# A change to a kernel

A Trainium2 kernel in raw Bass. Each change is traced through the code before it is run; then its result is given, and at the end why.

## The inputs

From the reference program:

~~~python
D_MODEL = 1024
BATCH = 1
SEQ = 1024
DEPTH = 1
DEC_BATCH = 8
DEC_SEQ = 4
PAST_LEN = 1024
PAGE_SIZE = 128
N_HEADS = 8
HEAD_DIM = 64
N_KV_HEADS = 2
GROUP = N_HEADS // N_KV_HEADS
NSA_WIDTH = N_HEADS * HEAD_DIM
KV_WIDTH = N_KV_HEADS * HEAD_DIM
CMP_LEN = 32
CMP_STRIDE = 16
CMP_HIDDEN = 128
SLC_BLK = 64
TOP_N = 16
WINDOW = 512
Q_BLOCK = 128
ROPE_THETA = 10000.0
ATTN_SCALE = HEAD_DIM ** -0.5
FORCE_BONUS = 1e4
NEG_INF = -1e30
GMLP_WIDTH = 512
GMLP_GROUPS = 8
GMLP_GROUP_DIM = GMLP_WIDTH // GMLP_GROUPS
GMLP_CHUNK = 128
N_MEM = 256
CROSS_HEADS = 4
CROSS_HEAD_DIM = D_MODEL // CROSS_HEADS
CROSS_SCALE = CROSS_HEAD_DIM ** -0.5
D_FF = -(-8 * D_MODEL // (3 * 256)) * 256
NORM_EPS = 1e-6
IN_SIZES = (NSA_WIDTH, KV_WIDTH, KV_WIDTH, KV_WIDTH, KV_WIDTH, KV_WIDTH, KV_WIDTH, N_HEADS * 3,
            GMLP_WIDTH, GMLP_WIDTH, D_MODEL, D_MODEL)
IN_WIDTH = sum(IN_SIZES)
IN_SPLITS = tuple(sum(IN_SIZES[:i + 1]) for i in range(len(IN_SIZES) - 1))
~~~

The reference program's inputs, by name, type and shape:

~~~text
x_prompt: float32 [1, 1024, 1024]
x_sample: float32 [8, 4, 1024]
mem_prompt: float32 [1, 256, 1024]
cache_cmp_k: float32 [1, 80, 128, 2, 64]
cache_cmp_v: float32 [1, 80, 128, 2, 64]
cache_slc_k: float32 [1, 80, 128, 2, 64]
cache_slc_v: float32 [1, 80, 128, 2, 64]
page_table: int32 [8, 8]
state_win_k: float32 [1, 8, 512, 2, 64]
state_win_v: float32 [1, 8, 512, 2, 64]
cache_mem_k: float32 [1, 8, 256, 4, 256]
cache_mem_v: float32 [1, 8, 256, 4, 256]
g_mix: float32 [1, 1024]
w_in: float32 [1, 1024, 4376]
cmp_pe: float32 [1, 2, 32, 64]
cmp_w1: float32 [1, 2, 32, 64, 128]
cmp_w2: float32 [1, 2, 128, 64]
gmlp_ln_g: float32 [1, 512]
gmlp_ln_b: float32 [1, 512]
gmlp_ws: float32 [1, 8, 128, 128]
gmlp_bs: float32 [1, 8, 128]
w_branch_a: float32 [1, 512, 1024]
w_branch_b: float32 [1, 512, 1024]
w_out: float32 [1, 1024, 1024]
g_cross: float32 [1, 1024]
g_mem: float32 [1, 1024]
w_cq: float32 [1, 1024, 1024]
w_ck: float32 [1, 1024, 1024]
w_cv: float32 [1, 1024, 1024]
w_co: float32 [1, 1024, 1024]
g_ffn: float32 [1, 1024]
w_gate: float32 [1, 1024, 2816]
w_up: float32 [1, 1024, 2816]
w_down: float32 [1, 2816, 1024]
g_final: float32 [1024]
~~~

## The kernel

This version passes the check below. Parts that the changes do not touch are left out, as marked.

~~~python
from contextlib import ExitStack
import numpy as np
import concourse.bass as bass
from concourse import mybir
# ... lines 5 to 10 stand in the diff
D = 1024
KD = D // P
NP = 1024
NB = 8
NS = 4
TS = NB * NS
T = NP + TS
NT = NP // P
CH = 3
C = T // CH
HD = 64
G = 4
CMP = 63
SRC = NB + 1
PAIRS = 512
PAGES = 8
N_POOL = 80
WIN = 512
NM = 256
FF = 2816
KF = FF // P
EPS = 1e-6
NEG = -1e30
# ... lines 34 to 87 left out
class Chain:
    def __init__(self, eng, sem):
        self.eng, self.sem, self.n = eng, sem, 0
    def __call__(self, ins):
        self.n += 1
        ins.then_inc(self.sem, 1)
        self.eng.wait_ge(self.sem, self.n)
class Stream:
    def __init__(self, sem, name, tiles, sets, loads=1):
        self.tiles, self.sets, self.loads = tiles, sets, loads
        self.w_in = [sem(f"{name}_w{s}") for s in range(2)]
        self.done = sem(f"{name}_done")
        self.freed = sem(f"{name}_freed")
    def load(self, sp, copies):
        with sp.Fori(0, self.tiles // 2) as it:
            for s in range(2):
                sp.wait_ge(self.done, 6 * it + 3 * s + 3)
                for dst, src in copies(2 * it + s, s):
                    sp.dma_start(dst, src).then_inc(self.w_in[s], 16)
    def multiply(self, pe, groups):
        pe.sem_inc(self.done, 6)
        with pe.Fori(0, self.tiles // 2) as it:
            for s in range(2):
                pe.wait_ge(self.w_in[s], 16 * self.loads * it + 16 * self.loads)
                for c in range(CH):
                    pe.wait_ge(self.freed, 6 * it + 3 * s + c + 1)
                    for out, terms in groups((3 * s + c) % self.sets, s, c):
                        for j, (lhsT, rhs) in enumerate(terms):
                            last = pe.matmul(out, lhsT, rhs, start=j == 0, stop=j == len(terms) - 1)
                    last.then_inc(self.done, 1)
    def take(self, eng, use):
        eng.sem_inc(self.freed, self.sets)
        with eng.Fori(0, self.tiles // 2) as it:
            for s in range(2):
# ... lines 122 to 127 stand in the diff
    with ExitStack() as top, nc.allow_non_contiguous_dma(reason="small tables"):
        taken = []
        def sem(name):
            taken.append(nc.alloc_semaphore(name))
            return taken[-1]
        def clear_semaphores():
            nc.clear_and_free_semaphores(taken)
            nc.all_engine_barrier()
            taken.clear()
        def sb(ctx, name, shape, dt=F32):
            return ctx.enter_context(nc.sbuf_tensor(name, shape, dt))
# ... lines 139 to 185 stand in the diff
        tp = banks(ctx, 4)
        const_in, ones_set = sem("const_in"), sem("ones_set")
        x_in = [sem(f"x_in{s}") for s in range(3)]
        turned = [sem(f"x_turned{h}") for h in range(2)]
        taken = [sem(f"x_taken{h}") for h in range(2)]
        with nc.Block() as block:
            @block.sync
            def _(sp):
                sp.dma_start(ident[:], i["c_ident"]).then_inc(const_in, 16)
                sp.dma_start(xin[0:TS, 2, :], i["x_sample"].rearrange("b s d -> (b s) d")).then_inc(x_in[2], 16)
                with sp.Fori(0, NT // 2) as it:
                    for s in range(2):
                        sp.wait_ge(turned[1], 2 * it + s + 1)
                        sp.dma_start(xin[:, s, :], i["x_prompt"][0, bass.ds((2 * it + s) * P, P), :]).then_inc(x_in[s], 16)
            @block.gpsimd
            def _(pool):
                pool.memset(ones[:], 1.0).then_inc(ones_set, 1)
            def turn(pe, h, s, rows, src):
                for k in range(4):
                    last = pe.transpose(tp[2 * h + s][:, k * P:k * P + rows], src[:, (4 * h + k) * P:(4 * h + k + 1) * P],
                                        ident[0:rows, 0:rows])
                last.then_inc(turned[h], 1)
            @block.tensor
            def _(pe):
                pe.wait_ge(const_in, 16 * 6)
                pe.sem_inc(turned[0], 2)
                pe.sem_inc(turned[1], 2)
# ... lines 213 to 219 left out
                for h in range(2):
                    pe.wait_ge(taken[h], NT + 1)
                    turn(pe, h, 0, TS, xin[0:TS, 2, :])
            def take(eng, h, copy):
                eng.sem_inc(taken[h], 2)
# ... lines 225 to 229 left out
                eng.wait_ge(turned[h], NT + 3)
# ... lines 231 to 233 left out
            def _(act):
                for n, name in enumerate(("g_mix", "g_cross", "g_mem", "g_ffn")):
                    act.dma_start(gains[:, n, :], i[name][0].rearrange("(k p) -> p k", p=P)).then_inc(const_in, 16)
                act.dma_start(gains[:, 4, :], i["g_final"].rearrange("(k p) -> p k", p=P)).then_inc(const_in, 16)
                take(act, 0, act.copy)
            @block.vector
            def _(dve):
                take(dve, 1, dve.tensor_copy)
def norm(nc, name, sem, sb, banks, src, dst, width, chunks, gains, g, ones):
    n = width // chunks
    with ExitStack() as ctx:
        sq = sb(ctx, f"{name}_sq", [P, 2, KD, n])
        part = sb(ctx, f"{name}_part", [P, chunks, n])
        std = sb(ctx, f"{name}_std", [P, chunks, n])
        ps = banks(ctx, chunks)
        squared, summed, spread, rooted, chain = (sem(f"{name}_{x}") for x in ("squared", "summed", "spread", "rooted", "chain"))
        with nc.Block() as block:
            @block.scalar
            def _(act):
                for c in range(chunks):
                    if c >= 2:
                        act.wait_ge(summed, c - 1)
                    act.square(sq[:, c % 2], src[:, 0:KD, c * n:(c + 1) * n]).then_inc(squared, 1)
                for c in range(chunks):
                    act.wait_ge(chain, c + 1)
                    act.sqrt(std[:, c], std[:, c]).then_inc(rooted, 1)
            @block.tensor
            def _(pe):
                for c in range(chunks):
                    pe.wait_ge(summed, c + 1)
                    pe.matmul(ps[c][:, 0:n], ones[:], part[:, c], start=True, stop=True).then_inc(spread, 1)
            @block.vector
            def _(dve):
                for c in range(chunks):
                    dve.wait_ge(squared, c + 1)
                    dve.tensor_reduce(part[:, c], sq[:, c % 2].rearrange("p k t -> p t k"), X, ALU.add).then_inc(summed, 1)
                ch = Chain(dve, chain)
                for c in range(chunks):
                    dve.wait_ge(spread, c + 1)
                    ch(dve.tensor_scalar(std[:, c], ps[c][:, 0:n], 1.0 / D, EPS, ALU.mult, ALU.add))
                for c in range(chunks):
                    dve.wait_ge(rooted, c + 1)
                    ch(dve.reciprocal(part[:, c], std[:, c]))
# ... lines 277 to 282 stand in the diff
        slots = sb(ctx, "in_w", [P, 4, KD, P])
        ps = banks(ctx, 6)
        parts = [(Stream(sem, "q", 4, 6, loads=2), qk, ACT.Copy, 0), (Stream(sem, "kv", 6, 6), qk[:, 4:10], ACT.Copy, 2),
                 (Stream(sem, "uv", 8, 6), uv, ACT.Gelu_apprx_tanh, 0)]
        def q_load(n, s):
            return [(slots[:, s, :, HD * h:HD * h + HD], w[:, :, bass.ds(n * HD + G * HD * h, HD)]) for h in range(2)]
        with nc.Block() as block:
            @block.sync
            def _(sp):
                parts[0][0].load(sp, q_load)
                parts[1][0].load(sp, lambda n, s: [(slots[:, 2 + s], w[:, :, bass.ds(4 * P + n * P, P)])])
                sp.wait_ge(parts[0][0].done, 6 + 3 * 4)
                parts[2][0].load(sp, lambda n, s: [(slots[:, s], w[:, :, bass.ds(U_COL + n * P, P)])])
            @block.tensor
            def _(pe):
                for n, (st, _, _, slot) in enumerate(parts):
                    if n:
                        before = parts[n - 1][0]
                        pe.wait_ge(before.freed, before.sets + 3 * before.tiles)
                    st.multiply(pe, lambda b, s, c: [(ps[b][:, 0:C], [(slots[:, slot + s, k, :], hT[:, k, cols(c)]) for k in range(KD)])])
            @block.scalar
            def _(act):
                for st, dst, func, _ in parts:
                    st.take(act, lambda n, b, c: act.activation(dst[:, bass.ds(n, 1), cols(c)].rearrange("p a t -> p (a t)"),
                                                                ps[b][:, 0:C], func))
ROPED = (0, 1, 2, 3, 4, 6, 8)
def rope(nc, i, sem, sb, banks, qk):
    with ExitStack() as ctx:
# ... lines 311 to 314 left out
        ps = banks(ctx, 2)
        table_in, rotated, done, sin_done = sem("table_in"), sem("rotated"), sem("roped"), sem("rope_sin")
        cos_done = sem("rope_cos")
        units = [(tile, c) for tile in ROPED for c in range(CH)]
        with nc.Block() as block:
            @block.sync
            def _(sp):
                for dst, name in ((cos, "c_cos"), (sin, "c_sin"), (rot, "c_rot")):
                    sp.dma_start(dst[:], i[name]).then_inc(table_in, 16)
            @block.tensor
            def _(pe):
                pe.wait_ge(table_in, 48)
                for u, (tile, c) in enumerate(units):
                    if u >= 2:
                        pe.wait_ge(sin_done, u - 1)
                    pe.matmul(ps[u % 2][:, 0:C], rot[:], qk[:, tile, cols(c)], start=True, stop=True).then_inc(rotated, 1)
            @block.gpsimd
            def _(pool):
                pool.wait_ge(table_in, 48)
                for u, (tile, c) in enumerate(units):
                    if u >= 2:
                        pool.wait_ge(done, u - 1)
                    pool.tensor_tensor(t[:, u % 2, 1], qk[:, tile, cols(c)], cos[:, cols(c)], ALU.mult).then_inc(cos_done, 1)
# ... lines 338 to 349 left out
def rows_and_gmlp(nc, i, o, sem, sb, banks, hT, qk, uv, vtok, gates, ident):
    with ExitStack() as ctx:
# ... lines 352 to 367 left out
        ps = banks(ctx, 8)
        loaded, lane0, lane_in, ws_turned, ws_kept = sem("gm_loaded"), sem("lane0"), sem("lane_in"), sem("ws_turned"), sem("ws_kept")
        a_full, b_full, v_full, s_full = (sem(f"rw_{x}_full") for x in "abvs")
        copied, v_kept, v_rooted, var_ready, chain, vn_ready, s_used = (
# ... lines 372 to 376 left out
        after = []
# ... lines 378 to 382 left out
        def at(t):
            return slice(t * P, t * P + rows(t))
        with nc.Block() as block:
# ... lines 386 to 403 left out
            def _(pool):
# ... lines 405 to 408 left out
                for t in range(NT + 1):
# ... lines 410 to 412 left out
                    for n, name in enumerate(("cmp_k", "cmp_v", "slc_k", "slc_v", "win_k", "win_v")):
                        if t < NT:
                            if n >= 4 and t < 4:
                                continue
                            dst = o[f"new_{name}_p"][0, 0].rearrange(flat)
                            r0 = t * P - (WIN if n >= 4 else 0)
                            dst = dst[r0:r0 + P]
                        elif n < 4:
                            dst = o[f"new_{name}_s"][0].rearrange("b s h d -> (b s) (h d)")
                        else:
                            dst = o[f"new_{name}_s"][0, :, WIN - NS:WIN].rearrange("b s h d -> b s (h d)")
# ... lines 424 to 487 left out
            def _(dve):
                ch = Chain(dve, chain)
# ... lines 490 to 543 left out
        ps = banks(ctx, 8)
        loaded, table_in, chain = sem("cmp_loaded"), sem("cmp_table"), sem("cmp_chain")
# ... lines 546 to 548 left out
        summed, bias_sum, bias_kept, gelu_done, out_done = (sem(f"cmp_{x}") for x in ("summed", "bsum", "bias", "gelu", "out"))
        rest_kept = sem("cmp_rest")
        halves = [(0, 5), (5, SRC)]
# ... lines 552 to 571 left out
            def _(sp):
                sp.dma_start(table[:], i["page_table"].rearrange("(o b) j -> o (b j)", o=1)).then_inc(table_in, 16)
                for k in range(2):
                    sp.dma_start(w1[:, k], i["cmp_w1"][0, k].rearrange("(j a) d f -> (a d) j f", a=2)).then_inc(loaded, 16)
                    sp.dma_start(pe_in[:, k], i["cmp_pe"][0, k].rearrange("(j a) d -> (a d) j", a=2)).then_inc(loaded, 16)
                sp.dma_start(w2[:], i["cmp_w2"][0].rearrange("k f d -> f k d")).then_inc(loaded, 16)
                gather(sp, 0)
            @block.gpsimd
            def _(pool):
                gather(pool, 1)
# ... lines 582 to 664 left out
            def _(act):
                keep(act, 0, act.copy)
            @block.vector
            def _(dve):
                keep(dve, 1, dve.tensor_copy)
                dve.wait_ge(out_done, 2)
                for n in range(3):
                    b0, b1 = 4 * n, min(4 * n + 4, SRC)
                    dve.tensor_copy(cv[:, b0:b1, :].rearrange("p b c -> p (b c)"), ps[n][0:CMP, 0:(b1 - b0) * P])
# ... lines 674 to 688 left out
        ps = banks(ctx, 4)
# ... lines 690 to 693 left out
        pv, chain, out_turned, out_kept = sem("at_pv"), sem("at_chain"), sem("at_out_turned"), sem("at_out_kept")
        units = [(t, None, None, "cmp") if n < 0 else (t, n // 4, n // 2 % 2, ("sel", "win")[n % 2])
                 for t in range(NT) for n in range(-1, 16)]
# ... lines 697 to 713 left out
            def _(sp):
                for dst, name in ((diag, "c_diag"), (far, "c_far"), (seen, "c_seen"), (hidden, "c_hidden")):
                    sp.dma_start(dst[:], i[name]).then_inc(loaded, 16)
# ... lines 717 to 877 left out
def attend_sample(nc, i, o, sem, sb, banks, qk, uv, gates, ck, cv, oT, ident):
# ... lines 879 to 881 left out
    with ExitStack() as ctx:
# ... lines 883 to 905 left out
        chain, ready, expd, cmp_p, probs_ready, summed, small_mm = (sem(f"sa_{x}") for x in ("chain", "ready", "exp", "cmp_p", "probs", "summed", "mm"))
        small_kept = sem("sa_small_kept")
        per = 12 + 1 + 4
        def gather(eng, q):
            eng.wait_ge(table_in, 16)
            for grp in range(2):
                for v, (pool, state) in enumerate((("cache_slc_k", "state_win_k"), ("cache_slc_v", "state_win_v"))):
                    pages = i[pool][0].rearrange("g p h d -> g p (h d)")
                    for bb in range(4):
# ... lines 915 to 923 left out
                        with eng.Fori(0, PAGES // 2) as j:
                            at = eng.value_load(table[0:1, bass.ds(2 * j + (b * PAGES + q), 1)], min_val=0, max_val=N_POOL - 1)
# ... lines 926 to 929 left out
        with nc.Block() as block:
            @block.sync
            def _(sp):
                sp.dma_start(table[:], i["page_table"].rearrange("(o b) j -> o (b j)", o=1)).then_inc(table_in, 16)
                for dst, name in ((same, "c_same"), (shared, "c_shared"), (new, "c_new"), (old, "c_old"), (row_of, "c_row_of"),
                                  (hg, "c_hg"), (block_no, "c_block")):
                    src = i[name].rearrange("p x j -> p (x j)") if name == "c_hg" else i[name]
# ... lines 937 to 941 left out
            def _(pool):
                pool.memset(q_rows[:], 0.0).then_inc(zeroed, 1)
                gather(pool, 1)
# ... lines 945 to 948 left out
            def _(pe):
# ... lines 950 to 954 left out
                def turn_keys(b):
                    grp, bb = b // 4, b % 4
                    load = 8 * grp + bb
# ... lines 958 to 985 left out
                for grp in range(2):
# ... lines 987 to 1010 left out
                    for b in range(b0, b0 + 4):
                        load = 8 * grp + 4 + b % 4
# ... lines 1013 to 1015 left out
                        terms = [(v[:, j], pT[:, j, r]) for j in range(12)]
# ... lines 1017 to 1021 left out
            def keep(eng, copy, which, grp, ns):
                for n in ns:
# ... lines 1024 to 1027 left out
                    src = tp[n % 2]
# ... lines 1029 to 1056 left out
            def _(dve):
                ch = Chain(dve, chain)
# ... lines 1059 to 1064 left out
                for grp in range(2):
# ... lines 1066 to 1097 left out
                    dve.tensor_scalar(probs[:, PW:PC], probs[:, PW:PC], one[:, 11:12], small[:, 1, 2:3], ALU.mult, ALU.mult).then_inc(probs_ready, 1)
# ... lines 1099 to 1104 left out
def merge(nc, i, sem, sb, banks, hT, oT, uv, qk):
# ... lines 1106 to 1108 left out
    with ExitStack() as ctx:
        slots = sb(ctx, "mg_w", [P, 2, 24, P])
        free = uv[:, 4:8, :].rearrange("p a t -> p (a t)")
        sg = free[:, 0:4 * C].rearrange("p (b m t) -> p b m t", b=2, m=2)
        prod = free[:, 4 * C:8 * C].rearrange("p (b m t) -> p b m t", b=2, m=2)
        ps = banks(ctx, 8)
        st = Stream(sem, "mg", 8, 2, loads=5)
        gated, chain = sem("mg_gated"), sem("mg_chain")
        with nc.Block() as block:
            @block.sync
            def _(sp):
                st.load(sp, lambda n, s: [
                    (slots[:, s, 0:8], w[:, :, bass.ds(GA_COL + n * P, P)]),
                    (slots[:, s, 8:16], w[:, :, bass.ds(GB_COL + n * P, P)]),
                    (slots[0:HD, s, 16:20], wa[0, :, :, bass.ds(n * P, P)]),
                    (slots[HD:P, s, 16:20], wa[1, :, :, bass.ds(n * P, P)]),
                    (slots[:, s, 20:24], wb[:, :, bass.ds(n * P, P)])])
            @block.tensor
            def _(pe):
                st.multiply(pe, lambda b, s, c: [
                    (ps[4 * b][:, 0:C], [(slots[:, s, k], hT[:, k, cols(c)]) for k in range(8)]),
                    (ps[4 * b + 1][:, 0:C], [(slots[:, s, 8 + k], hT[:, k, cols(c)]) for k in range(8)]),
                    (ps[4 * b + 2][:, 0:C], [(slots[:, s, 16 + k], oT[:, k, cols(c)]) for k in range(4)]),
                    (ps[4 * b + 3][:, 0:C], [(slots[:, s, 20 + k], uv[:, k, cols(c)]) for k in range(4)])])
            @block.scalar
            def _(act):
                with act.Fori(0, 4) as it:
                    for j in range(6):
                        act.wait_ge(st.done, 6 * it + j + 7)
                        act.wait_ge(chain, 18 * it + 3 * j + 3)
                        for m in range(2):
                            last = act.activation(sg[:, j % 2, m], ps[4 * (j % 2) + m][:, 0:C], ACT.Sigmoid)
                        last.then_inc(gated, 1)
            @block.vector
            def _(dve):
                dve.sem_inc(st.freed, 2)
                dve.sem_inc(chain, 6)
                with dve.Fori(0, 4) as it:
                    for j in range(6):
                        b = j % 2
                        dve.wait_ge(gated, 6 * it + j + 1)
                        dve.wait_ge(chain, 18 * it + 3 * j + 3)
                        dve.tensor_tensor(prod[:, b, 0], sg[:, b, 0], ps[4 * b + 2][:, 0:C], ALU.mult).then_inc(chain, 1)
                        dve.tensor_tensor(prod[:, b, 1], sg[:, b, 1], ps[4 * b + 3][:, 0:C], ALU.mult).then_inc(chain, 1)
                        dve.wait_ge(chain, 18 * it + 3 * j + 8)
# ... lines 1154 to 1225 stand in the diff
        hmT = sb(outer, "hmT", [P, KD, NM])
        with ExitStack() as ctx:
            rows = sb(ctx, "mem_rows", [P, 2, D])
            tp = banks(ctx, 4)
            mem_in, turned = sem("mem_in"), sem("mem_turned")
            with nc.Block() as block:
                @block.sync
                def _(sp):
                    sp.dma_start(rows[:], i["mem_prompt"][0].rearrange("(m p) c -> p m c", p=P)).then_inc(mem_in, 16)
                @block.tensor
                def _(pe):
                    pe.wait_ge(mem_in, 16)
                    for m in range(2):
                        for h in range(2):
                            for k in range(4):
                                last = pe.transpose(tp[2 * m + h][:, k * P:(k + 1) * P], rows[:, m, (4 * h + k) * P:(4 * h + k + 1) * P], ident[:])
                            last.then_inc(turned, 1)
                @block.vector
                def _(dve):
                    for m in range(2):
                        for h in range(2):
                            dve.wait_ge(turned, 2 * m + h + 1)
                            dve.tensor_copy(memT[:, 4 * h:4 * h + 4, m * P:(m + 1) * P], tp[2 * m + h][:].rearrange("p (k c) -> p k c", k=4))
        norm(nc, "mem", sem, sb, banks, memT, hmT, NM, 1, gains, g, ones)
        with ExitStack() as ctx:
            slots = sb(ctx, "mem_w", [P, 2, KD, 512])
            rows = memT[:].rearrange("p k m -> p (k m)").rearrange("p (m c) -> p m c", m=2)
            ps = banks(ctx, 4)
            w_in = [sem(f"mem_w{s}") for s in range(2)]
            done, kept, turned, row_kept, stored = (sem(f"mkv_{x}") for x in ("done", "kept", "turned", "rows", "stored"))
            with nc.Block() as block:
                @block.sync
                def _(sp):
                    for n in range(4):
                        if n >= 2:
                            sp.wait_ge(done, (4, 8)[n - 2])
                        w = i[("w_ck", "w_cv")[n // 2]][0].rearrange("(k p) n -> p k n", p=P)
                        sp.dma_start(slots[:, n % 2], w[:, :, (n % 2) * 512:(n % 2) * 512 + 512]).then_inc(w_in[n % 2], 16)
                    for n, (src, name) in enumerate(((rows, "new_mem_k_p"), (mv, "new_mem_v_p"))):
                        sp.wait_ge(row_kept, 4 * n + 4)
                        sp.dma_start(o[name][0, 0].rearrange("(m p) h d -> p m (h d)", p=P), src[:]).then_inc(stored, 16)
                    sp.wait_ge(stored, 32)
                @block.tensor
                def _(pe):
                    for n in range(8):
                        pe.wait_ge(w_in[n // 4], 16)
# ... lines 1272 to 1276 left out
                        last.then_inc(done, 1)
# ... lines 1278 to 1295 left out
                def _(act):
                    for n in range(8):
                        act.wait_ge(done, n + 1)
                        act.copy(mkT[:, n, :], ps[n % 2][:, 0:NM]).then_inc(kept, 1)
                @block.vector
                def _(dve):
                    for u in range(8):
                        dve.wait_ge(turned, u + 1)
                        if u < 4:
                            dst = rows[:, u // 2, 512 * (u % 2):512 * (u % 2) + 512]
                        else:
                            dst = mv[:, u % 2, 512 * (u // 2 - 2):512 * (u // 2 - 2) + 512]
                        dve.tensor_copy(dst, ps[2 + u % 2][:]).then_inc(row_kept, 1)
CSCALE = (D // 4) ** -0.5
def cross_prompt(nc, sem, sb, banks, uv, qk, mkT, mv, ident):
    with ExitStack() as ctx:
# ... lines 1312 to 1316 left out
        ps = banks(ctx, 6)
        q_in, score, peak, expd, normed, pt, pt_kept, pv, out_kept, chain = (
# ... lines 1319 to 1321 left out
            def _(pool):
                with pool.Fori(0, NT // 2) as it:
                    for s in range(2):
                        pool.wait_ge(score, 8 * it + 4 * s + 4)
                        pool.tensor_copy(qt[:, s], uv[:, :, bass.ds((2 * it + s) * P, P)]).then_inc(q_in, 1)
# ... lines 1327 to 1389 left out
def cross_sample(nc, i, sem, sb, banks, uv, qk, ident):
    with ExitStack() as ctx:
# ... lines 1392 to 1400 left out
        zeroed, q_ready, keys, score, peak, expd, normed, pt, pt_kept, pv, chain = (
# ... lines 1402 to 1404 left out
        loads = [(name, 4 * grp + b) for grp in range(2) for name in ("cache_mem_k", "cache_mem_v") for b in range(4)]
        with nc.Block() as block:
# ... lines 1407 to 1417 left out
            def _(pool):
                pool.memset(q_rows[:], 0.0).then_inc(zeroed, 1)
            @block.tensor
            def _(pe):
                pe.wait_ge(q_ready, KD)
                for grp in range(2):
# ... lines 1424 to 1446 left out
                    for bb in range(4):
# ... lines 1448 to 1450 left out
                        for k in range(KD):
                            r = 32 * bb + NS * (k // 2)
                            at = k * TS + NS * b
# ... lines 1454 to 1467 left out
            def _(act):
                for grp in keep(act, act.copy, 1):
                    act.wait_ge(peak, grp + 1)
                    act.activation(probs[:, grp], sc[grp][:, 0:NM], ACT.Exp, bias=one[:, grp, 0:1], scale=CSCALE,
                                   accum_out=one[:, grp, 1:2]).then_inc(expd, 1)
# ... lines 1473 to 1517 left out
            def _(act):
                keep(act, 0, act.copy)
            @block.vector
            def _(dve):
                keep(dve, 1, dve.tensor_copy)
# ... lines 1523 to 1552 left out
~~~

## The check

Each version is built for the chip and then run in the instruction-level simulator with its race detector on. The run must end, and the outputs must be finite and agree with the reference within bounds. A version can fail by a data race, a semaphore race, a deadlock, NaN or inf, wrong values, a read of memory that it has not written, or a refusal by the build. The simulator fills memory that was never written with NaN and refuses most reads of bytes that still belong to an earlier tile.

## Change 1, to the kernel above

~~~diff
--- before.py
+++ after.py
@@ -5,6 +5,7 @@
 ALU = mybir.AluOpType
 ACT = mybir.ActivationFunctionType
 F32 = mybir.dt.float32
+F32R = mybir.dt.float32r
 I32 = mybir.dt.int32
 X = mybir.AxisListType.X
 P = 128
@@ -122,6 +123,59 @@
                 for c in range(CH):
                     eng.wait_ge(self.done, 6 * it + 3 * s + c + 7)
                     use(2 * it + s, (3 * s + c) % self.sets, c).then_inc(self.freed, 1)
+class SplitStream:
+    def __init__(self, sb, sem, ctx, name, depth, sets):
+        self.sets = sets
+        self.raw = sb(ctx, f"{name}_raw", [P, 2, depth, P])
+        self.w_hi = sb(ctx, f"{name}_w_hi", [P, 2, depth, P], F32R)
+        self.w_lo = sb(ctx, f"{name}_w_lo", [P, 2, depth, P], F32R)
+        self.w_in = [sem(f"{name}_w{s}") for s in range(2)]
+        self.rounded, self.split, self.done, self.freed = (sem(f"{name}_{x}") for x in ("rounded", "split", "done", "freed"))
+    def load(self, sp, first, tiles, copies):
+        with sp.Fori(0, tiles // 2) as it:
+            for s in range(2):
+                sp.wait_ge(self.split, 2 * it + (first + s + 1))
+                for dst, src in copies(2 * it + s, self.raw[:, s]):
+                    sp.dma_start(dst, src).then_inc(self.w_in[s], 16)
+    def start_split(self, pool):
+        pool.sem_inc(self.split, 2)
+    def split_weights(self, pool, first, tiles, depth):
+        with pool.Fori(0, tiles // 2) as it:
+            for s in range(2):
+                raw, hi, lo = (x[:, s, 0:depth] for x in (self.raw, self.w_hi, self.w_lo))
+                pool.wait_ge(self.w_in[s], 32 * it + (16 * first + 32))
+                pool.wait_ge(self.done, 6 * it + (3 * first + 3 * s + 3))
+                pool.tensor_copy(hi, raw).then_inc(self.rounded, 1)
+                pool.wait_ge(self.rounded, 2 * it + (first + s + 1))
+                pool.tensor_tensor(lo, raw, hi.bitcast(F32), ALU.subtract).then_inc(self.split, 1)
+    def start_multiply(self, pe):
+        pe.sem_inc(self.done, 6)
+    def multiply(self, pe, first, tiles, groups, ready=None):
+        with pe.Fori(0, tiles // 2) as it:
+            for s in range(2):
+                pe.wait_ge(self.split, 2 * it + (first + s + 3))
+                for c in range(CH):
+                    if ready is not None:
+                        pe.wait_ge(ready, c + 1)
+                    pe.wait_ge(self.freed, 6 * it + (3 * first + 3 * s + c + 1))
+                    for out, k0, terms in groups((3 * s + c) % self.sets, c):
+                        for k, (x_hi, x_lo) in enumerate(terms):
+                            hi, lo = self.w_hi[:, s, k0 + k, :], self.w_lo[:, s, k0 + k, :]
+                            pe.matmul(out, hi, x_hi, start=k == 0, stop=False)
+                            pe.matmul(out, hi, x_lo, start=False, stop=False)
+                            last = pe.matmul(out, lo, x_hi, start=False, stop=k == len(terms) - 1)
+                    last.then_inc(self.done, 1)
+    def start_take(self, eng):
+        eng.sem_inc(self.freed, self.sets)
+    def take(self, eng, first, tiles, use):
+        with eng.Fori(0, tiles // 2) as it:
+            for s in range(2):
+                for c in range(CH):
+                    eng.wait_ge(self.done, 6 * it + (3 * first + 3 * s + c + 7))
+                    use(2 * it + s, (3 * s + c) % self.sets, c).then_inc(self.freed, 1)
+def halves(raw, src, depth):
+    h = depth // 2
+    return [(raw[:, 0:h], src[:, 0:h]), (raw[:, h:depth], src[:, h:depth])]
 def cols(c):
     return slice(c * C, c * C + C)
 def build(nc, i, o):
@@ -139,47 +193,55 @@
         def banks(ctx, n):
             return [ctx.enter_context(nc.psum_tensor(f"bank{k}_{nc.next_id()}", [P, 512], F32)) for k in range(n)]
         xT = sb(top, "xT", [P, KD, T])
-        hT = sb(top, "hT", [P, KD, T])
         ident = sb(top, "ident", [P, P])
         ones = sb(top, "ones", [P, P])
         gains = sb(top, "gains", [P, 5, KD])
         G_MIX, G_CROSS, G_MEM, G_FFN, G_FINAL = range(5)
+        def halved(ctx, name):
+            return sb(ctx, f"{name}_hi", [P, KD, T], F32R), sb(ctx, f"{name}_lo", [P, KD, T], F32R)
         load_x(nc, i, sem, sb, banks, xT, ident, ones, gains)
-        norm(nc, "mix", sem, sb, banks, xT, hT, T, CH, gains, G_MIX, ones)
         with ExitStack() as mid:
             qk = sb(mid, "qk", [P, 10, T])
-            uv = sb(mid, "uv", [P, 8, T])
-            with ExitStack() as att:
-                vtok = sb(att, "vtok", [P, NT, 2, P])
-                gates = sb(att, "gates", [P, NT + 1, 24])
+            with ExitStack() as mix:
+                hT = sb(mix, "hT", [P, KD, T])
+                norm(nc, "mix", sem, sb, banks, xT, hT, T, CH, gains, G_MIX, ones)
+                uv = sb(mix, "uv", [P, 8, T])
+                vtok = sb(mix, "vtok", [P, NT, 2, P])
+                gates = sb(mix, "gates", [P, NT + 1, 24])
                 project(nc, i, sem, sb, banks, hT, qk, uv)
                 rope(nc, i, sem, sb, banks, qk)
                 rows_and_gmlp(nc, i, o, sem, sb, banks, hT, qk, uv, vtok, gates, ident)
-                ck = sb(att, "ck", [P, SRC, CMP])
-                cv = sb(att, "cv", [CMP, SRC, P])
-                compress(nc, i, o, sem, sb, banks, uv, ck, cv, ident)
-                oT = sb(att, "oT", [P, G, T])
-                attend_prompt(nc, i, sem, sb, banks, qk, vtok, gates, ck, cv, oT, ident)
-                attend_sample(nc, i, o, sem, sb, banks, qk, uv, gates, ck, cv, oT, ident)
-                clear_semaphores()
-                merge(nc, i, sem, sb, banks, hT, oT, uv, qk)
-            add_product(nc, "out", sem, sb, banks, i["w_out"][0], qk, xT, KD)
-            norm(nc, "cross", sem, sb, banks, xT, hT, T, CH, gains, G_CROSS, ones)
-            plain_product(nc, "cq", sem, sb, banks, i["w_cq"][0], hT, uv)
+                with ExitStack() as att:
+                    ck = sb(att, "ck", [P, SRC, CMP])
+                    cv = sb(att, "cv", [CMP, SRC, P])
+                    compress(nc, i, o, sem, sb, banks, uv, ck, cv, ident)
+                    oT = sb(att, "oT", [P, G, T])
+                    attend_prompt(nc, i, sem, sb, banks, qk, vtok, gates, ck, cv, oT, ident)
+                    attend_sample(nc, i, o, sem, sb, banks, qk, uv, gates, ck, cv, oT, ident)
+                    clear_semaphores()
+                    merge(nc, i, sem, sb, banks, hT, oT, uv, qk)
+            cqT = sb(mid, "cqT", [P, KD, T])
+            with ExitStack() as parts:
+                hi, lo = halved(parts, "mix")
+                add_product(nc, "out", sem, sb, banks, i["w_out"][0], qk, hi, lo, xT)
+                norm_split(nc, "cross", sem, sb, banks, xT, hi, lo, gains, G_CROSS, ones)
+                plain_product(nc, "cq", sem, sb, banks, i["w_cq"][0], hi, lo, cqT)
             with ExitStack() as mem:
                 mkT = sb(mem, "mkT", [P, KD, NM])
                 mv = sb(mem, "mv", [P, 2, D])
                 memory(nc, i, o, sem, sb, banks, mkT, mv, ident, ones, gains, G_MEM)
-                cross_prompt(nc, sem, sb, banks, uv, qk, mkT, mv, ident)
-            cross_sample(nc, i, sem, sb, banks, uv, qk, ident)
-            add_product(nc, "co", sem, sb, banks, i["w_co"][0], qk, xT, KD)
-        norm(nc, "ffn", sem, sb, banks, xT, hT, T, CH, gains, G_FFN, ones)
+                cross_prompt(nc, sem, sb, banks, cqT, qk, mkT, mv, ident)
+            cross_sample(nc, i, sem, sb, banks, cqT, qk, ident)
+            with ExitStack() as parts:
+                hi, lo = halved(parts, "cross")
+                add_product(nc, "co", sem, sb, banks, i["w_co"][0], qk, hi, lo, xT)
         with ExitStack() as ffn:
-            aT = sb(ffn, "aT", [P, KF, T])
-            gate_up(nc, i, sem, sb, banks, hT, aT)
-            add_product(nc, "down", sem, sb, banks, i["w_down"][0], aT, xT, KF)
-        norm(nc, "final", sem, sb, banks, xT, hT, T, CH, gains, G_FINAL, ones)
-        store_y(nc, o, sem, sb, banks, hT, ident)
+            hi, lo = halved(ffn, "ffn")
+            norm_split(nc, "ffn", sem, sb, banks, xT, hi, lo, gains, G_FFN, ones)
+            feed_forward(nc, i, sem, sb, banks, hi, lo, xT)
+        yT = sb(top, "yT", [P, KD, T])
+        norm(nc, "final", sem, sb, banks, xT, yT, T, CH, gains, G_FINAL, ones)
+        store_y(nc, o, sem, sb, banks, yT, ident)
 def load_x(nc, i, sem, sb, banks, xT, ident, ones, gains):
     with ExitStack() as ctx:
         xin = sb(ctx, "xin", [P, 3, D])
@@ -277,6 +339,56 @@
                     for k in range(KD):
                         dve.scalar_tensor_tensor(dst[:, k, c * n:(c + 1) * n], src[:, k, c * n:(c + 1) * n], gains[:, g, k:k + 1],
                                                  part[:, c], ALU.mult, ALU.mult)
+def norm_split(nc, name, sem, sb, banks, src, hi, lo, gains, g, ones):
+    units = [(c, k) for c in range(CH) for k in range(KD)]
+    with ExitStack() as ctx:
+        sq = sb(ctx, f"{name}_sq", [P, 2, KD, C])
+        part = sb(ctx, f"{name}_part", [P, CH, C])
+        h = sb(ctx, f"{name}_h", [P, 4, C])
+        ps = banks(ctx, CH)
+        squared, summed, spread, rooted, chain, scaled, rounded, split = (
+            sem(f"{name}_{x}") for x in ("squared", "summed", "spread", "rooted", "chain", "scaled", "rounded", "split"))
+        with nc.Block() as block:
+            @block.scalar
+            def _(act):
+                for c in range(CH):
+                    if c >= 2:
+                        act.wait_ge(summed, c - 1)
+                    act.square(sq[:, c % 2], src[:, 0:KD, cols(c)]).then_inc(squared, 1)
+                for c in range(CH):
+                    act.wait_ge(chain, c + 1)
+                    act.sqrt(part[:, c], part[:, c]).then_inc(rooted, 1)
+                for u, (c, k) in enumerate(units):
+                    act.wait_ge(scaled, u + 1)
+                    act.copy(hi[:, k, cols(c)], h[:, u % 4]).then_inc(rounded, 1)
+            @block.tensor
+            def _(pe):
+                for c in range(CH):
+                    pe.wait_ge(summed, c + 1)
+                    pe.matmul(ps[c][:, 0:C], ones[:], part[:, c], start=True, stop=True).then_inc(spread, 1)
+            @block.gpsimd
+            def _(pool):
+                for u, (c, k) in enumerate(units):
+                    pool.wait_ge(rounded, u + 1)
+                    pool.tensor_tensor(lo[:, k, cols(c)], h[:, u % 4], hi[:, k, cols(c)].bitcast(F32), ALU.subtract).then_inc(split, 1)
+            @block.vector
+            def _(dve):
+                for c in range(CH):
+                    dve.wait_ge(squared, c + 1)
+                    dve.tensor_reduce(part[:, c], sq[:, c % 2].rearrange("p k t -> p t k"), X, ALU.add).then_inc(summed, 1)
+                ch = Chain(dve, chain)
+                for c in range(CH):
+                    dve.wait_ge(spread, c + 1)
+                    ch(dve.tensor_scalar(part[:, c], ps[c][:, 0:C], 1.0 / D, EPS, ALU.mult, ALU.add))
+                for c in range(CH):
+                    dve.wait_ge(rooted, c + 1)
+                    ch(dve.reciprocal(part[:, c], part[:, c]))
+                    for k in range(KD):
+                        u = KD * c + k
+                        if u >= 4:
+                            dve.wait_ge(split, u - 3)
+                        dve.scalar_tensor_tensor(h[:, u % 4], src[:, k, cols(c)], gains[:, g, k:k + 1],
+                                                 part[:, c], ALU.mult, ALU.mult).then_inc(scaled, 1)
 def project(nc, i, sem, sb, banks, hT, qk, uv):
     w = i["w_in"][0].rearrange("(k p) n -> p k n", p=P)
     with ExitStack() as ctx:
@@ -1154,72 +1266,127 @@
                         dve.sem_inc(st.freed, 1)
                         dve.tensor_tensor(qk[:, bass.ds(2 * it + j // 3, 1), cols(j % 3)].rearrange("p a t -> p (a t)"),
                                           prod[:, b, 0], prod[:, b, 1], ALU.add).then_inc(chain, 1)
-def add_product(nc, name, sem, sb, banks, w, src, xT, k_tiles):
+def add_product(nc, name, sem, sb, banks, w, src, hi, lo, xT):
     w = w.rearrange("(k p) n -> p k n", p=P)
     with ExitStack() as ctx:
-        slots = sb(ctx, f"{name}_w", [P, 2, k_tiles, P])
         ps = banks(ctx, 6)
-        st = Stream(sem, name, KD, 6)
+        st = SplitStream(sb, sem, ctx, name, KD, 6)
+        rounded, split = sem(f"{name}_x_rounded"), sem(f"{name}_x_split")
         with nc.Block() as block:
             @block.sync
             def _(sp):
-                st.load(sp, lambda n, s: [(slots[:, s], w[:, :, bass.ds(n * P, P)])])
+                st.load(sp, 0, KD, lambda n, raw: halves(raw, w[:, :, bass.ds(n * P, P)], KD))
+            @block.gpsimd
+            def _(pool):
+                st.start_split(pool)
+                st.split_weights(pool, 0, KD, KD)
             @block.tensor
             def _(pe):
-                st.multiply(pe, lambda b, s, c: [(ps[b][:, 0:C], [(slots[:, s, k, :], src[:, k, cols(c)]) for k in range(k_tiles)])])
+                st.start_multiply(pe)
+                st.multiply(pe, 0, KD, lambda b, c: [(ps[b][:, 0:C], 0, [(hi[:, k, cols(c)], lo[:, k, cols(c)]) for k in range(KD)])],
+                            ready=split)
+            @block.scalar
+            def _(act):
+                for c in range(CH):
+                    act.copy(hi[:, :, cols(c)], src[:, 0:KD, cols(c)]).then_inc(rounded, 1)
             @block.vector
             def _(dve):
+                for c in range(CH):
+                    dve.wait_ge(rounded, c + 1)
+                    dve.tensor_tensor(lo[:, :, cols(c)], src[:, 0:KD, cols(c)], hi[:, :, cols(c)].bitcast(F32), ALU.subtract).then_inc(split, 1)
                 def use(n, b, c):
                     x = xT[:, bass.ds(n, 1), cols(c)].rearrange("p a t -> p (a t)")
                     return dve.tensor_tensor(x, x, ps[b][:, 0:C], ALU.add)
-                st.take(dve, use)
-def plain_product(nc, name, sem, sb, banks, w, src, dst):
+                st.start_take(dve)
+                st.take(dve, 0, KD, use)
+def plain_product(nc, name, sem, sb, banks, w, hi, lo, dst):
     w = w.rearrange("(k p) n -> p k n", p=P)
     with ExitStack() as ctx:
-        slots = sb(ctx, f"{name}_w", [P, 2, KD, P])
         ps = banks(ctx, 6)
-        st = Stream(sem, name, KD, 6)
+        st = SplitStream(sb, sem, ctx, name, KD, 6)
         with nc.Block() as block:
             @block.sync
             def _(sp):
-                st.load(sp, lambda n, s: [(slots[:, s], w[:, :, bass.ds(n * P, P)])])
+                st.load(sp, 0, KD, lambda n, raw: halves(raw, w[:, :, bass.ds(n * P, P)], KD))
+            @block.gpsimd
+            def _(pool):
+                st.start_split(pool)
+                st.split_weights(pool, 0, KD, KD)
             @block.tensor
             def _(pe):
-                st.multiply(pe, lambda b, s, c: [(ps[b][:, 0:C], [(slots[:, s, k, :], src[:, k, cols(c)]) for k in range(KD)])])
+                st.start_multiply(pe)
+                st.multiply(pe, 0, KD, lambda b, c: [(ps[b][:, 0:C], 0, [(hi[:, k, cols(c)], lo[:, k, cols(c)]) for k in range(KD)])])
             @block.scalar
             def _(act):
-                st.take(act, lambda n, b, c: act.copy(dst[:, bass.ds(n, 1), cols(c)].rearrange("p a t -> p (a t)"), ps[b][:, 0:C]))
-def gate_up(nc, i, sem, sb, banks, hT, aT):
-    wg, wu = (i[n][0].rearrange("(k p) n -> p k n", p=P) for n in ("w_gate", "w_up"))
+                st.start_take(act)
+                st.take(act, 0, KD, lambda n, b, c: act.copy(dst[:, bass.ds(n, 1), cols(c)].rearrange("p a t -> p (a t)"), ps[b][:, 0:C]))
+def feed_forward(nc, i, sem, sb, banks, hi, lo, xT):
+    DEPTH = 6
+    GROUPS = [(f, min(DEPTH, KF - f)) for f in range(0, KF, DEPTH)]
+    wg, wu, wd = (i[n][0].rearrange("(k p) n -> p k n", p=P) for n in ("w_gate", "w_up", "w_down"))
     with ExitStack() as ctx:
-        slots = sb(ctx, "gu_w", [P, 2, 2, KD, P])
-        sg = sb(ctx, "silu", [P, 3, C])
+        a_hi = sb(ctx, "a_hi", [P, DEPTH, T], F32R)
+        a_lo = sb(ctx, "a_lo", [P, DEPTH, T], F32R)
+        sg = sb(ctx, "silu", [P, 2, C])
+        act_t = sb(ctx, "ff_act", [P, 2, C])
         ps = banks(ctx, 6)
-        st = Stream(sem, "gu", KF, 3, loads=2)
-        silu = sem("silu_done")
+        st = SplitStream(sb, sem, ctx, "ff", 2 * KD, 3)
+        silu, chain = sem("ff_silu"), sem("ff_chain")
+        plan, at = [], 0
+        for f, size in GROUPS:
+            plan.append((at, at + size, f, size))
+            at += size + KD
         with nc.Block() as block:
             @block.sync
             def _(sp):
-                st.load(sp, lambda n, s: [(slots[:, s, 0], wg[:, :, bass.ds(n * P, P)]), (slots[:, s, 1], wu[:, :, bass.ds(n * P, P)])])
+                for up_at, down_at, f, size in plan:
+                    st.load(sp, up_at, size, lambda n, raw: [(raw[:, 0:KD], wg[:, :, bass.ds(n * P + f * P, P)]),
+                                                            (raw[:, KD:2 * KD], wu[:, :, bass.ds(n * P + f * P, P)])])
+                    st.load(sp, down_at, KD, lambda n, raw: halves(raw, wd[:, f:f + size, bass.ds(n * P, P)], size))
+            @block.gpsimd
+            def _(pool):
+                st.start_split(pool)
+                for up_at, down_at, f, size in plan:
+                    st.split_weights(pool, up_at, size, 2 * KD)
+                    st.split_weights(pool, down_at, KD, size)
             @block.tensor
             def _(pe):
-                st.multiply(pe, lambda b, s, c: [(ps[2 * b + m][:, 0:C], [(slots[:, s, m, k, :], hT[:, k, cols(c)]) for k in range(KD)])
-                                                 for m in range(2)])
+                st.start_multiply(pe)
+                for up_at, down_at, f, size in plan:
+                    st.multiply(pe, up_at, size, lambda b, c: [
+                        (ps[2 * b + m][:, 0:C], m * KD, [(hi[:, k, cols(c)], lo[:, k, cols(c)]) for k in range(KD)]) for m in range(2)])
+                    pe.wait_ge(chain, 3 * CH * (f + size))
+                    st.multiply(pe, down_at, KD, lambda b, c: [
+                        (ps[2 * b][:, 0:C], 0, [(a_hi[:, k, cols(c)], a_lo[:, k, cols(c)]) for k in range(size)])])
             @block.scalar
             def _(act):
-                with act.Fori(0, KF // 2) as it:
-                    for j in range(6):
-                        act.wait_ge(st.done, 6 * it + j + 7)
-                        act.wait_ge(st.freed, 6 * it + j + 1)
-                        act.activation(sg[:, j % 3], ps[2 * (j % 3)][:, 0:C], ACT.Silu).then_inc(silu, 1)
+                for up_at, _, f, size in plan:
+                    with act.Fori(0, size // 2) as it:
+                        for j in range(6):
+                            act.wait_ge(st.done, 6 * it + (CH * up_at + j + 7))
+                            if j >= 2 or f > 0:
+                                act.wait_ge(chain, 18 * it + (3 * (CH * f + j) - 3))
+                            act.activation(sg[:, j % 2], ps[2 * (j % 3)][:, 0:C], ACT.Silu).then_inc(silu, 1)
             @block.vector
             def _(dve):
-                dve.sem_inc(st.freed, 3)
-                with dve.Fori(0, KF // 2) as it:
-                    for j in range(6):
-                        dve.wait_ge(silu, 6 * it + j + 1)
-                        dve.tensor_tensor(aT[:, bass.ds(2 * it + j // 3, 1), cols(j % 3)].rearrange("p a t -> p (a t)"),
-                                          sg[:, j % 3], ps[2 * (j % 3) + 1][:, 0:C], ALU.mult).then_inc(st.freed, 1)
+                st.start_take(dve)
+                for up_at, down_at, f, size in plan:
+                    with dve.Fori(0, size // 2) as it:
+                        for j in range(6):
+                            u = CH * f + j
+                            a = act_t[:, j % 2]
+                            to_hi, to_lo = (x[:, bass.ds(2 * it + j // 3, 1), cols(j % 3)].rearrange("p a t -> p (a t)") for x in (a_hi, a_lo))
+                            dve.wait_ge(silu, 6 * it + (u + 1))
+                            dve.tensor_tensor(a, sg[:, j % 2], ps[2 * (j % 3) + 1][:, 0:C], ALU.mult).then_inc(chain, 1)
+                            dve.wait_ge(chain, 18 * it + (3 * u + 1))
+                            dve.sem_inc(st.freed, 1)
+                            dve.tensor_copy(to_hi, a).then_inc(chain, 1)
+                            dve.wait_ge(chain, 18 * it + (3 * u + 2))
+                            dve.tensor_tensor(to_lo, a, to_hi.bitcast(F32), ALU.subtract).then_inc(chain, 1)
+                    def use(n, b, c):
+                        x = xT[:, bass.ds(n, 1), cols(c)].rearrange("p a t -> p (a t)")
+                        return dve.tensor_tensor(x, x, ps[2 * b][:, 0:C], ALU.add)
+                    st.take(dve, down_at, KD, use)
 def memory(nc, i, o, sem, sb, banks, mkT, mv, ident, ones, gains, g):
     with ExitStack() as outer:
         memT = sb(outer, "memT", [P, KD, NM])
~~~

### Trace

1. The diff, in order.
   - `F32R` is a new dtype name.
   - `SplitStream` uses buffers `raw`, `w_hi`, `w_lo` (two slots each) and semaphores `w_in[2]`, `rounded`, `split`, `done`, `freed`. `halves` yields two copies.
   - `build`: `hT`, `uv`, `vtok` and `gates` move into `mix`; `cqT`, `yT` and `hi`/`lo` pairs appear; `cross_*` read `cqT`.
   - `norm_split`: `sq`, `part`, `h[4]`, three banks, eight semaphores.
   - `add_product` and `plain_product`: six banks, the split stream.
   - `feed_forward` replaces `gate_up` and the "down" product: `a_hi`, `a_lo`, `sg[2]`, `act_t[2]`, six banks, `silu`, `chain`.

2. Space, in bytes per partition.
   - `xT` is 8·1056·4 = 33792; with `ident`, `ones` and `gains` (512+512+160) it is 34976.
   - `qk` 42240, `cqT` 33792 and `hi`/`lo` 67584 bring it to 178592.
   - `norm_split` adds 22528 + 4224 + 5632 = 32384, giving 210976. The Trainium skill (SBUF) puts the usable space at about 208 KiB. It fits by about 1,800.
   - In `feed_forward`, 34976 + 67584 + 50688 + 2816 + 2816 + 3·16384 = 208032. It fits too.

3. `load` and `split_weights`, with n = first + 2·it + s.
   - `sp.wait_ge(self.split, 2 * it + (first + s + 1))` is n+1 and `split` starts at 2, so tile n−2 must be split before its `raw` slot is overwritten. n=0 needs 1 and passes; n=7 needs 8, which is six splits (tiles 0..5).
   - `w_in[s]` at `32 * it + (16 * first + 32)` counts two 16s per tile of that parity. With first=14, it=0 that is 256 = 8 tiles·32, right for tile 14 as eighth of slot 0. Starts 0, 6, 14, 20, 28, 34, 42, 46 are all even, so slot parity holds.
   - `done` ≥ 3n+3 with 6 preloaded means tiles 0..n−2 are multiplied before `w_hi`/`w_lo` are rewritten.
   - Could the Pool subtraction read a stale `hi`? The wait on `rounded` at n+1 stands between the two Pool instructions, as the GPSIMD page of the Trainium skill asks when another core's data is read. Closed.

4. `multiply` and `take`.
   - Unit m = 3n+c waits `split` ≥ n+3, which is tile n complete, and `freed` ≥ m+1.
   - With sets=6, m=6 needs 7, so use 0 is over and bank 0 is free. With sets=3, m=3 needs 4, again use 0.
   - `take` waits `done` ≥ m+7, which is 6 preloaded plus m+1 units. The increment sits on the last matmul of the unit, so both outputs of an up unit are covered.
   - In `add_product`, `ready` at c+1 covers `hi` and `lo` of chunk c, since the subtraction waits for `rounded`. Closed.

5. `norm_split`.
   - `part[:, c]` is now rewritten in place. PE reads it first, and `dve.wait_ge(spread, c + 1)` precedes the rewrite. The square root waits `chain` c+1, and the reciprocal waits `rooted`.
   - Could h[u%4] be overwritten early? u=4 waits `split` ≥ 1, the subtraction of unit 0, which itself waited for the copy. u=23 waits 20, unit 19. Closed.
   - All banks are read by DVE or written by PE under `spread`.

6. New operands.
   - The matmul operands `w_hi`, `w_lo`, `hi`, `lo`, `a_hi`, `a_lo` are all written as `F32R` by an engine copy or subtraction, none by DMA.
   - GpSimd touches only SBUF tensors. Each output is 352 fp32 wide, inside one bank.
   - `cqT` is written by `plain_product` on all 8 k-tiles before `cross_prompt` reads it under that name.

7. `feed_forward`, banks and `a_hi`.
   - Units are u = 3f + 6·it + j. An up unit uses banks 2·(j%3) and 2·(j%3)+1.
   - `dve.sem_inc(st.freed, 1)` follows `wait_ge(chain, 3u+1)`, so the multiply has read its bank, and `silu` shows that ScalarE has read the other.
   - PE waits `chain` ≥ 9·(f+size), for f=0 54 = 18 units·3, before reading `a_hi`. DVE writes the next group's `a_hi` only after `take` has seen every down unit in `done`. Closed.

8. `feed_forward`, `sg[:, j % 2]`. Is the reader of a slot always finished before ScalarE overwrites it?
   - The guard is `if j >= 2 or f > 0: act.wait_ge(chain, 18 * it + (3 * (CH * f + j) - 3))`, meaning units up to u−2 are complete.
   - First trip, f=0, it=0: j=0 and j=1 need no wait; j=2 waits 3, unit 0 complete; j=5 waits 12, units 0..3. Right.
   - Second trip, f=0, it=1: j=0 is unit 6, and the Python condition is false on every trip of that loop, so no `chain` wait is issued. It writes `sg[:, 0]`, whose previous reader is unit 4.

9. Does another line order unit 6's write after unit 4's read?
   - ScalarE waits only `done` ≥ 6+0+0+7 = 13, which is PE unit 6.
   - PE unit 6 waited `freed` ≥ 7 = 3 preloaded + 4, which is DVE units 0..3. Unit 4's `sem_inc` would be the fifth.
   - PE's `split` wait leads to Pool, which waits `done` and `w_in`, neither of which depends on DVE.
   - ScalarE's own earlier wait, unit 5 at `chain` 12, covers units 0..3. Unit 4's multiply would raise it to 13.
   - So `dve.tensor_tensor(a, sg[:, j % 2], ...)` of unit 4 and the ScalarE write of unit 6 have no order.
   - j=1 is the same: unit 7 implies `freed` ≥ 8, units 0..4, while `sg[:, 1]` was last read by unit 5. The third trip (it=2, units 12 and 13) repeats it against units 10 and 11. For f>0 the wait exists on all j: f=6, it=0, j=0 waits 3·18−3 = 51, units 0..16, which covers unit 16's slot.

10. `act_t[:, j % 2]` is written and read by DVE alone. Unit u waits `chain` 3u+2 before its last subtraction, and unit u+1's wait on its own later increment 3(u+1)+1 follows it, so slot reuse two units later is covered.

11. Weighing. The slots, banks, space and counters of the split stream hold up. The open fault is the first group's missing `chain` wait on trips 1 and 2. PE needs 48 matmuls per unit, so in time DVE would probably be far ahead and the values would come out right; the accesses still lack an order, and a detector that follows required semaphore values should report unit 4's read against unit 6's write. The forecast is a data race on `silu`, with a chance left that the detector takes the values actually seen.

Verdict before the run: it fails with a data race (chance of passing: 17 in 100).

### Result

The version failed with a data race.

~~~text
RaceCondition: Single-core race (core 0)
WRITE(silu) without proper synchronization with prior op READ(silu) which is DVE instruction #1572, but this WRITE is only synchronized with DVE instructions through #1571.
Prior Instruction I-16147 : DVE TensorTensor wait:S[ff_silu]>=R[DVE_tmp_16144] out=[dt.float32@ff_act_set:[[704, 128], [1, 352]]] in=[dt.float32@silu_set:[[704, 128], [1, 352]], dt.float32@bank3_13442_set:[[512, 128], [1, 352]]] op=AluOpType.mult  update:S[ff_chain]++1
Current Instruction I-15848 : ACT Activation wait:S[ff_done]>=R[Activation_tmp_15845] out=[dt.float32@silu_set:[[704, 128], [1, 352]]] in=[dt.float32@bank0_13439_set:[[512, 128], [1, 352]], 0, 1, 0] func=ActivationFunctionType.Silu  update:S[ff_silu]++1
~~~

## Trying a fix

Steps 8 and 9 found this. The message's READ is the DVE multiply of `sg`, one instruction (#1572) beyond those that ACT's `silu` WRITE is ordered after (#1571). Waiting for unit m-2 in `freed` works on every trip: its value starts at 2, within the preload of 3.

~~~diff
--- before.py
+++ after.py
@@ -1365,6 +1365,5 @@
                         for j in range(6):
                             act.wait_ge(st.done, 6 * it + (CH * up_at + j + 7))
-                            if j >= 2 or f > 0:
-                                act.wait_ge(chain, 18 * it + (3 * (CH * f + j) - 3))
+                            act.wait_ge(st.freed, 6 * it + (CH * up_at + j + 2))
                             act.activation(sg[:, j % 2], ps[2 * (j % 3)][:, 0:C], ACT.Silu).then_inc(silu, 1)
             @block.vector
~~~

For stream unit m, `freed` at m+2 means the preload of 3 plus units 0 to m-2. Each up unit's `sem_inc` follows the `chain` wait on its multiply, so the slot's reader is finished; down units are counted through `up_at`. Units 0 and 1 pass on the preload, and unit 2 waits only for unit 0. The new risks are a detector complaint about increments from two kinds of instruction, or a value fault so far hidden. Chance of passing: 86 in 100.

The patched version passed the check.

The pass confirms that `freed` at m+2 orders each `sg` reuse, and that no fault hidden behind the first one shows in the check; the patched version was not run on a chip. It cures the fault and keeps the change. The first `silu` write of each later group now also waits for the take of the last down unit but one, and the second for the take of the last. The printed code shows no second place with this slip.

## Why change 1 failed

Python decides `if j >= 2 or f > 0:` while it emits the loop body, so a skip meant for trip 0 of `act.Fori` holds on trips 1 and 2 as well. In `gate_up`, `sg` had three slots and an unconditional wait on `st.freed`.

The Trainium skill's architecture page calls unsynchronised access by parallel engines a real hazard. A chip could overwrite the slot early (not run).

The trace in hindsight. The forecast was right, and steps 8 and 9 decided it. The message's bank3 and bank0 agree with `j` = 4 and `j` = 0, likely units 4 and 6.

One false remark, in step 9: Pool waits `done` and `w_in`, "neither of which depends on DVE". `done` is raised by PE after `pe.wait_ge(self.freed, ...)`, and DVE raises `freed`. The conclusion stands: for tile 2 the wait is `done` ≥ 9, three real units, and unit 2 needs `freed` ≥ 3, the preset alone.

The result settles step 11's doubt: the detector reported the missing order. The other pairs that step 9 lists are not named by the message; the patched version gives all of them the missing wait with the same line, and it passed.

To carry over. When a wait is put under a Python condition inside a hardware loop such as `Fori`, check the body on the second trip: a wait left out for the sake of the first trip is left out on all of them.
